# Transformer layer: windowed attention, gated delta rule and product-key experts

A Trainium2 kernel in raw Bass, and a series of changes to it. Each change is traced through the code, then its result is given.

The kernel runs eight blocks of 128 tokens in a `Fori` loop on each of the five engines. The sync engine streams 23 weight chunks per block through the two `chunk` buffers. The tensor engine projects, scores and accumulates in PSUM banks, the scalar engine evacuates banks and evaluates table functions, the vector engine does the elementwise work and the top-k searches, and the GpSimd engine issues 128 gathers of expert rows per block, one row per token each, into an eight-slot `ring`. Engines are ordered only by semaphores: a `Signal` counts a fixed number of increments per block, and `at(n, k)` gives the threshold for the k-th increment of block `n`. Inside one engine, `then` and `first` wait for an instruction's own completion before the next one starts.

## The inputs

The reference program's inputs, by name, type and shape:

~~~text
x: float32 [1, 1024, 1024]
positions: int32 [1, 1024]
w_in: float32 [1024, 2824]
attn_sinks: float32 [8]
conv_w: float32 [4, 1536]
a_log: float32 [4]
dt_bias: float32 [4]
dn_norm_g: float32 [128]
w_out: float32 [1024, 1024]
ln1_g: float32 [1024]
ln1_b: float32 [1024]
peer_w_query: float32 [1024, 2048]
peer_sub_keys: float32 [8, 2, 128, 128]
peer_u: float32 [16384, 1024]
peer_v: float32 [16384, 1024]
ln2_g: float32 [1024]
ln2_b: float32 [1024]
~~~

## The kernel

This version passes the check below. Parts that the changes do not touch are left out, as marked.

~~~python
import math
from contextlib import ExitStack
import numpy as np
import concourse.bass as bass
from concourse import mybir
from concourse.alu_op_type import AluOpType as ALU
ACT = mybir.ActivationFunctionType
AX = mybir.AxisListType
F32, I32, U32 = mybir.dt.float32, mybir.dt.int32, mybir.dt.uint32
P = 128
SEQ, D = 1024, 1024
NB = SEQ // P
KT = D // P
HEADS, KV, HD = 8, 2, 64
GROUP = HEADS // KV
HALF = HD // 2
DH, DK = 4, 128
CHUNK = 64
TAPS = 4
PH, KEYS, TOPK = 8, 128, 16
LISTS = 2 * PH
SLOTS = PH * TOPK
ALPHA = 2.0 ** 0.25
LN_EPS, RMS_EPS, L2_EPS = 1e-5, 1e-6, 1e-6
NEG = -1e30
LOWEST = -3e38
W = 256
IN_CHUNKS = (HEADS * HD + 2 * KV * HD + 4 * DH * DK) // W
OUT_CHUNKS = D // W
Q_CHUNKS = LISTS * P // W
CHUNKS = IN_CHUNKS + OUT_CHUNKS + Q_CHUNKS
RING = 8
GROUPED = 4
DIAGS = 4
TWO_PI = (6.28125, 2029.0 / 2 ** 20, 2 * math.pi - 6.28125 - 2029.0 / 2 ** 20)
CONSTS = {}
# ... lines 37 to 42 left out
CONST_COLS = _at
def constants():
# ... lines 45 to 57 left out
        "freq": row(np.float32(10000.0) ** (-np.arange(HALF, dtype=np.float32) / np.float32(HALF))),
        "eps_ln": full(LN_EPS), "eps_rms": full(RMS_EPS), "eps_l2": full(L2_EPS),
        "ln_qscale": full(math.log(DK ** -0.5)),
    }
    return np.concatenate([np.asarray(parts[k], np.float32) for k in CONSTS], axis=1)
class Signal:
    def __init__(self, sem, per_block):
        self.sem, self.per_block = sem, per_block
    def at(self, n, k):
        return self.sem, n * self.per_block + k
def build(nc, io):
    ctx = ExitStack()
    with ctx:
        def sb(name, cols, dt=F32, parts=P):
            return ctx.enter_context(nc.sbuf_tensor(name, [parts, cols], dt))
        def sem(name):
            return ctx.enter_context(nc.semaphore(name))
        def signal(name, per_block=1):
            return Signal(sem(name), per_block)
        bank = [ctx.enter_context(nc.psum_tensor(f"bank{i}", [P, 512], F32)) for i in range(6)]
        expert_sum = [ctx.enter_context(nc.psum_tensor(f"expert_sum{i}", [P, 512], F32)) for i in range(2)]
        const = sb("const", CONST_COLS)
        C = {k: const[:, a:b] for k, (a, b) in CONSTS.items()}
        ln1g, ln1b, ln2g, ln2b = (sb(x, D) for x in ("ln1g_sb", "ln1b_sb", "ln2g_sb", "ln2b_sb"))
        w_ba = sb("w_ba", KT * 2 * DH)
        sub_keys = sb("sub_keys", LISTS * KEYS)
        conv_w = sb("conv_w", 3 * DH * TAPS)
# ... lines 85 to 112 left out
        def tile(i, k=1):
            return arena[:, i * 512:(i + k) * 512]
        def by_head(ap, h=DH):
            return ap.rearrange("p (h c) -> p h c", h=h)
        def col(i, k=1):
            return small[:, i:i + k]
        def over_cols(ap, k):
            return ap.unsqueeze(2).to_broadcast([P, ap.shape[1], k])
        def over_heads(ap, h):
            return ap.unsqueeze(1).to_broadcast([P, h, ap.shape[1]])
        S_BETA, S_EB, S_AX, S_NX, S_MN, S_SP, S_G, S_GC, S_GL, S_EGC, S_BG, S_KD = (4 * i for i in range(12))
        S_MAX, S_NMAX, S_SUM, S_SNK, S_DEN, S_RIN = (48 + 8 * i for i in range(6))
        S_SS, S_VE, S_LN, S_R, S_T = (96 + 4 * i for i in range(5))
        S_BN, S_MV, S_RS = 120, 132, 136
        S_GM, S_GS, S_GR = 160, 168, 176
        S_RT = 184
        setup_in = sem("setup_in")
        passed = sem("passed")
        setup_steps = sem("setup_steps")
        state_zero = sem("state_zero")
        angles = sem("angles")
        tables = sem("tables")
        neg_a_ready = sem("neg_a_ready")
        xT_in = signal("xT_in", 16)
        x_loaded = signal("x_loaded", 16)
        chunk_in = [signal(f"chunk_in{i}", 16 * ((CHUNKS + 1 - i) // 2)) for i in range(2)]
        chunk_used = signal("chunk_used", CHUNKS)
        att_copied = signal("att_copied", 2)
        conv_copied = signal("conv_copied", 3)
        z_copied = signal("z_copied", 1)
        roped = signal("roped", 2)
        att_T = signal("att_T", 2)
        att_Tc = signal("att_Tc", 3)
        scored = signal("scored", 4)
        masked = signal("masked", 4)
        neg_max = signal("neg_max", 1)
        probs = signal("probs", 9)
        probs_T = signal("probs_T", 4)
        probs_Tc = signal("probs_Tc", 4)
        att_o = signal("att_o", 1)
        att_kept = signal("att_kept", 1)
        att_out = signal("att_out", 1)
        tap0 = signal("tap0", 3 * DH)
        conv_step = signal("conv_step", 3 * DH * (TAPS - 1))
        conv_tail = signal("conv_tail", 1)
        silu_done = signal("silu_done", 2)
        squares = signal("squares", 1)
        norms = signal("norms", 2)
        inv_norms = signal("inv_norms", 1)
        qk_normed = signal("qk_normed", 1)
        gate_pre = signal("gate_pre", 1)
# ... lines 164 to 185 left out
        solved = signal("solved", 2)
        solved_copied = signal("solved_copied", 2)
        w_state = signal("w_state", 2)
        v_new = signal("v_new", 2)
        o_done = signal("o_done", 2)
        kv_done = signal("kv_done", 2)
        state_new = signal("state_new", 2)
        o_copied = signal("o_copied", 2)
        o_squares = signal("o_squares", 1)
        o_ms = signal("o_ms", 1)
        root = signal("root", 3)
        dn_out = signal("dn_out", 1)
        o_T = signal("o_T", 2)
        o_Tc = signal("o_Tc", 2)
        residual = signal("residual", 1)
        var_ready = signal("var_ready", 2)
        x1_ready = signal("x1_ready", 1)
        x1_T = signal("x1_T", 2)
        x1_Tc = signal("x1_Tc", 2)
        queries_c = signal("queries_c", 4)
        key_scores = signal("key_scores", 4)
        key_scores_c = signal("key_scores_c", 4)
        best_sub = signal("best_sub", 1)
        best_exp = signal("best_exp", 1)
        chosen = signal("chosen", 2)
        gathered = [signal(f"gathered{i}", 16 * SLOTS // RING) for i in range(RING)]
        dotted = signal("dotted", SLOTS)
        gelued = signal("gelued", SLOTS // GROUPED)
        weighted = signal("weighted", SLOTS // GROUPED)
        diag_ready = signal("diag_ready", SLOTS)
        added = signal("added", SLOTS)
        out_ready = signal("out_ready", 1)
        stored = signal("stored", 16)
        DVE_STEPS, ACT_STEPS = 131, 7
        dve_done = signal("dve_done", DVE_STEPS)
        act_done = signal("act_done", ACT_STEPS)
        conv3 = conv_in[:, :].rearrange("p (t c) -> p t c", t=3 * DH)
        convo = conv[:, :].rearrange("p (t c) -> p t c", t=3 * DH)
        keysT = k_keys[:, :].rearrange("p (g c) -> p g c", g=KV)
        vrows = v_rows[:, :].rearrange("p (s c) -> p s c", s=2)
        ring3 = ring[:, :].rearrange("p (r c) -> p r c", r=RING)
        A_ROT, A_T = 16, 18
        A_QT = 21
        A_P, A_PT = 0, 4
        A_ATT = 14
        att = arena[:, A_ATT * 512:(A_ATT + 2) * 512]
        A_SQ = 23
        (A_UG, A_EG, A_DD, A_DI, A_DT, A_A, A_NT, A_E32, A_E64, A_R, A_N2, A_N2T, A_N4, A_N4T, A_N8,
         A_Z, A_TT, A_KBG, A_KDEC, A_VB, A_QKT, A_QDT, A_U, A_WT, A_VN) = range(25)
        A_N, A_O = A_UG, A_DD
        A_QP, A_S, A_CAND, A_HOT, A_BEST = 0, 4, 8, 12, 16
        best = [arena[:, (A_BEST * 512 + i * LISTS * TOPK):(A_BEST * 512 + (i + 1) * LISTS * TOPK)] for i in range(3)]
        best_v, best_i, best_if = best[0], best[1].bitcast(U32), best[2]
        top = [arena[:, (A_BEST + 2) * 512 + i * SLOTS:(A_BEST + 2) * 512 + (i + 1) * SLOTS] for i in range(5)]
        top_v, top_p, pos_hi, pos_lo, pos_u = top[0], top[1].bitcast(U32), top[2], top[3], top[4].bitcast(U32)
        rot = arena[:, A_ROT * 512:A_ROT * 512 + 640].rearrange("p (h c) -> p h c", c=HD)
        rtmp = [arena[:, A_T * 512 + 320 * i:A_T * 512 + 320 * (i + 1)].rearrange("p (h c) -> p h c", c=HALF)
                for i in range(4)]
        positions_in = arena[:, 0:NB].bitcast(I32)
        block = ctx.enter_context(nc.Block())
        setup = 16 * 13
        def alone(eng):
            eng.sem_inc(passed, 1)
        @block.sync
        def _(sp):
            for dst, src in ((const, io["consts"]), (w_ba, io["w_ba"]), (sub_keys, io["sub_keys"]),
                             (conv_w, io["conv_w"])):
                sp.dma_start(dst[:, :], src).then_inc(setup_in, 16)
            sp.dma_start(positions_in, io["positions"]).then_inc(setup_in, 16)
            for dst, src in ((ln1g, "ln1_g"), (ln1b, "ln1_b"), (ln2g, "ln2_g"), (ln2b, "ln2_b"), (neg_a, "a_log"),
                             (dt_b, "dt_bias"), (norm_g, "dn_norm_g"), (sinks, "attn_sinks")):
                sp.dma_start(dst[:, :], io[src].partition_broadcast(P)).then_inc(setup_in, 16)
            with sp.Fori(0, NB) as n:
                sp.wait_ge(*chunk_used.at(n, 0))
                alone(sp)
                sp.dma_start(xT[:, :], io["xT"][bass.ds(n, 1), :, :].rearrange("n p c -> (n p) c")).then_inc(xT_in.sem, 16)
                sp.wait_ge(*residual.at(n, 0))
                alone(sp)
                sp.dma_start(x_in[:, :], io["x"][bass.ds(n, 1), :, :].rearrange("n p c -> (n p) c")).then_inc(x_loaded.sem, 16)
                for c in range(CHUNKS):
                    sp.wait_ge(*chunk_used.at(n, max(c - 1, 0)))
                    alone(sp)
                    sp.dma_start(chunk[c % 2][:, :], io["weights"][c]).then_inc(chunk_in[c % 2].sem, 16)
            sp.wait_ge(*stored.at(NB, 0))
        @block.gpsimd
        def _(pool):
            with pool.Fori(0, NB) as n:
                pool.wait_ge(*chosen.at(n, 1))
                for j in range(SLOTS):
                    pool.wait_ge(*added.at(n, max(j - RING + 1, 0)))
                    alone(pool)
                    pool.indirect_dma_start(
                        out=ring[:, (j % RING) * 2 * D:(j % RING + 1) * 2 * D], out_offset=None, in_=io["uv"],
                        in_offset=bass.IndirectOffsetOnAxis(ap=expert[:, j:j + 1], axis=0),
                    ).then_inc(gathered[j % RING].sem, 16)
        @block.tensor
        def _(pe):
            ident = C["ident"]
            xTv = xT[:, :].rearrange("p (k c) -> p k c", k=KT)
            oTv = oT[:, :].rearrange("p (k c) -> p k c", k=KT)
            ch = [c[:, :].rearrange("p (k c) -> p k c", k=KT) for c in chunk]
            ba = w_ba[:, :].rearrange("p (k c) -> p k c", k=KT)
            sk = sub_keys[:, :].rearrange("p (l c) -> p l c", l=LISTS)
            def use_chunk(n, c):
                pe.wait_ge(*chunk_in[c % 2].at(n, 16 * (c // 2 + 1)))
                return ch[c % 2]
            def tokens_out(n, c, out, act):
                w = use_chunk(n, c)
                for k in range(KT):
                    mm = pe.matmul(out, act[:, k, :], w[:, k, :], start=(k == 0), stop=(k == KT - 1))
                mm.then_inc(chunk_used.sem, 1)
            def channels_out(n, c, outs, act):
                w = use_chunk(n, c)
                for i, out in enumerate(outs):
                    for k in range(KT):
                        mm = pe.matmul(out, w[:, k, i * P:(i + 1) * P], act[:, k, :], start=(k == 0), stop=(k == KT - 1))
                mm.then_inc(chunk_used.sem, 1)
            def each_head(out, lhsT, rhs):
                for h in range(DH):
                    hs = slice(h * P, (h + 1) * P)
                    mm = pe.matmul(out[:, hs], lhsT[:, hs], rhs[:, hs], start=True, stop=True)
                return mm
            def turn_each(out, in_, k=4, parts=P):
                for h in range(k):
                    mm = pe.transpose(out[:, h * P:(h + 1) * P], in_[:, h * P:(h + 1) * P], ident)
                return mm
            pe.wait_ge(setup_in, setup)
            with pe.Fori(0, NB) as n:
                pe.wait_ge(*xT_in.at(n, 16))
                pe.wait_ge(*key_scores_c.at(n, 0))
                tokens_out(n, 0, bank[0][:, 0:W], xTv)
                tokens_out(n, 1, bank[0][:, W:2 * W], xTv)
                for k in range(KT):
                    pe.matmul(bank[1][:, W:W + 2 * DH], xTv[:, k, :], ba[:, k, :], start=(k == 0), stop=(k == KT - 1))
                tokens_out(n, 2, bank[1][:, 0:W], xTv)
                for t in range(3):
                    for i in range(2):
                        channels_out(n, 3 + 2 * t + i, [bank[3 + t][:, (2 * i + j) * P:(2 * i + j + 1) * P] for j in range(2)], xTv)
                tokens_out(n, 9, bank[2][:, 0:W], xTv)
                tokens_out(n, 10, bank[2][:, W:2 * W], xTv)
                pe.wait_ge(*roped.at(n, 2))
                pe.wait_ge(*att_copied.at(n, 2))
                alone(pe)
                for h in range(HEADS):
                    mm = pe.transpose(bank[h // 4][0:HD, (h % 4) * P:(h % 4 + 1) * P], rot[:, h, :], ident)
                mm.then_inc(att_T.sem, 1)
                pe.wait_ge(*z_copied.at(n, 1))
                alone(pe)
                for g in range(KV):
                    mm = pe.transpose(bank[2][0:HD, g * P:(g + 1) * P], rot[:, HEADS + g, :], ident)
                mm.then_inc(att_T.sem, 1)
                pe.wait_ge(*att_Tc.at(n, 3))
                pe.wait_ge(*conv_copied.at(n, 3))
                for h in range(HEADS):
                    mm = pe.matmul(bank[2 + h // 2][:, (h % 2) * 2 * P:(h % 2 + 1) * 2 * P],
                                   arena[0:HD, A_QT * 512 + h * P:A_QT * 512 + (h + 1) * P], keysT[:, h // GROUP, :],
                                   start=True, stop=True)
                    if h % 2:
                        mm.then_inc(scored.sem, 1)
                pe.wait_ge(*masked.at(n, 4))
                for h in range(HEADS):
# ... lines 347 to 351 left out
                    if h % 2:
                        mm.then_inc(probs_T.sem, 1)
                for h in range(HEADS):
                    if h % 2 == 0:
                        pe.wait_ge(*probs_Tc.at(n, h // 2 + 1))
                    g = h // GROUP
                    for s in range(2):
                        i = 2 * h + s
                        mm = pe.matmul(bank[4][:, h * HD:(h + 1) * HD], arena[:, A_PT * 512 + i * P:A_PT * 512 + (i + 1) * P],
                                       vrows[:, s, g * HD:(g + 1) * HD], start=(s == 0), stop=(s == 1))
                mm.then_inc(att_o.sem, 1)
                pe.wait_ge(*squares.at(n, 1))
                for i in range(2):
# ... lines 365 to 411 left out
                for c, (bw, bo, bk) in enumerate(((3, 2, 4), (5, 0, 1))):
                    rows = slice(c * CHUNK, (c + 1) * CHUNK)
                    if c == 0:
                        pe.wait_ge(*state_new.at(n, 0))
                    else:
                        pe.wait_ge(*state_new.at(n, 1))
                    each_head(bank[bw], tile(A_WT), state[:, :]).then_inc(w_state.sem, 1)
                    pe.wait_ge(*v_new.at(n, c + 1))
                    for h in range(DH):
                        hs = slice(h * P, (h + 1) * P)
                        mm = pe.matmul(bank[bk][:, hs], tile(A_KDEC)[rows, hs], tile(A_VN)[rows, hs], start=True, stop=True)
                    mm.then_inc(kv_done.sem, 1)
                    for h in range(DH):
                        hs = slice(h * P, (h + 1) * P)
                        pe.matmul(bank[bo][:, hs], tile(A_QDT)[:, hs], state[:, hs], start=True, stop=False)
                        mm = pe.matmul(bank[bo][:, hs], tile(A_QKT)[rows, hs], tile(A_VN)[rows, hs], start=False, stop=True)
                    mm.then_inc(o_done.sem, 1)
                pe.wait_ge(*dn_out.at(n, 1))
                for i in range(2):
# ... lines 431 to 441 left out
                for i, b in enumerate((5, 0, 1, 2)):
# ... lines 443 to 445 left out
                    for j in range(4):
                        l = 4 * i + j
                        mm = pe.matmul(bank[b][:, j * P:(j + 1) * P], arena[:, A_QP * 512 + l * P:A_QP * 512 + (l + 1) * P],
                                       sk[:, l, :], start=True, stop=True)
                    mm.then_inc(key_scores.sem, 1)
                pe.wait_ge(*out_ready.at(n, 0))
                for j in range(SLOTS):
                    pe.wait_ge(*gathered[j % RING].at(n, 16 * (j // RING + 1)))
                    pe.wait_ge(*diag_ready.at(n, j + 1))
                    for i in range(2):
                        mm = pe.matmul(expert_sum[i][:, :], diag[:, (j % DIAGS) * P:(j % DIAGS + 1) * P],
                                       ring3[:, j % RING, D + i * 512:D + (i + 1) * 512],
                                       start=(j == 0), stop=(j == SLOTS - 1))
                    mm.then_inc(added.sem, 1)
        @block.scalar
        def _(act):
            steps = [0]
            def then(n, ins):
                steps[0] += 1
                ins.then_inc(act_done.sem, 1)
                act.wait_ge(*act_done.at(n, steps[0]))
            def rsqrt_start(n, out, in_, eps):
                then(n, act.activation(out, in_, ACT.Ln, bias=eps))
                act.activation(out, out, ACT.Exp, scale=-0.5).then_inc(root.sem, 1)
            act.wait_ge(setup_in, setup)
            act.activation(neg_a[:, :], neg_a[:, :], ACT.Exp).then_inc(neg_a_ready, 1)
            act.wait_ge(angles, 1)
            act.activation(sin[:, :], sin[:, :], ACT.Sin).then_inc(tables, 1)
            act.activation(cos[:, :], cos[:, :], ACT.Sin).then_inc(tables, 1)
            with act.Fori(0, NB) as n:
                act.wait_ge(*chunk_used.at(n, 2))
                act.copy(att[:, 0:512], bank[0][:, :]).then_inc(att_copied.sem, 1)
                act.wait_ge(*chunk_used.at(n, 3))
                act.copy(att[:, 512:776], bank[1][:, 0:264]).then_inc(att_copied.sem, 1)
                act.wait_ge(*conv_tail.at(n, 0))
                act.wait_ge(state_zero, 1)
                for t in range(3):
                    act.wait_ge(*chunk_used.at(n, 5 + 2 * t))
                    act.copy(conv3[:, DH * t:DH * (t + 1), TAPS - 1:TAPS - 1 + P], by_head(bank[3 + t][:, :])).then_inc(conv_copied.sem, 1)
                act.wait_ge(*chunk_used.at(n, IN_CHUNKS))
                act.copy(z[:, :], bank[2][:, :]).then_inc(z_copied.sem, 1)
                act.wait_ge(*gate_pre.at(n, 1))
                act.activation(col(S_EB, DH), att[:, 768:772], ACT.Exp, scale=-1.0)
                then(n, act.activation(col(S_SP, DH), col(S_MN, DH), ACT.Exp))
                act.activation(col(S_SP, DH), col(S_SP, DH), ACT.Ln, bias=1.0).then_inc(gate_exp.sem, 2)
                act.wait_ge(*att_T.at(n, 1))
                for i in range(2):
                    act.copy(arena[0:HD, (A_QT + i) * 512:(A_QT + i + 1) * 512], bank[i][0:HD, :]).then_inc(att_Tc.sem, 1)
                act.wait_ge(*att_T.at(n, 2))
                act.wait_ge(*att_kept.at(n, 0))
                act.copy(keysT[:, :, P:2 * P], by_head(bank[2][0:HD, 0:2 * P], KV)).then_inc(att_Tc.sem, 1)
                act.wait_ge(*conv_copied.at(n, 3))
# ... lines 498 to 512 left out
                act.copy(keysT[:, :, 0:P], keysT[:, :, P:2 * P])
                act.copy(vrows[:, 0, :], vrows[:, 1, :]).then_inc(att_kept.sem, 1)
                act.wait_ge(*norms.at(n, 2))
                for i in range(2):
# ... lines 517 to 548 left out
                act.wait_ge(*var_ready.at(n, 1))
                rsqrt_start(n, col(S_RT), col(S_MV + 1), C["eps_ln"])
                for i, b in enumerate((5, 0)):
                    act.wait_ge(*x1_T.at(n, i + 1))
                    act.copy(oT[:, i * 512:(i + 1) * 512], bank[b][:, :]).then_inc(x1_Tc.sem, 1)
                for i in range(4):
                    act.wait_ge(*chunk_used.at(n, IN_CHUNKS + OUT_CHUNKS + 2 * (i + 1)))
                    act.copy(tile(A_QP + i), bank[1 + i][:, :]).then_inc(queries_c.sem, 1)
                for i, b in enumerate((5, 0, 1, 2)):
                    act.wait_ge(*key_scores.at(n, i + 1))
                    act.copy(tile(A_S + i), bank[b][:, :]).then_inc(key_scores_c.sem, 1)
                act.wait_ge(*best_sub.at(n, 1))
                act.activation(gate[:, :], gate[:, :], ACT.Exp).then_inc(best_exp.sem, 1)
                for q in range(SLOTS // GROUPED):
                    s = slice(q * GROUPED, (q + 1) * GROUPED)
                    act.wait_ge(*dotted.at(n, (q + 1) * GROUPED))
                    act.activation(h_raw[:, s], h_raw[:, s], ACT.Gelu).then_inc(gelued.sem, 1)
                    act.wait_ge(*weighted.at(n, q + 1))
                    for j in range(q * GROUPED, (q + 1) * GROUPED):
                        act.wait_ge(*added.at(n, max(j - DIAGS + 1, 0)))
                        act.activation(diag[:, (j % DIAGS) * P:(j % DIAGS + 1) * P], C["ident"], ACT.Copy,
                                       scale=h_w[:, j:j + 1]).then_inc(diag_ready.sem, 1)
                act.wait_ge(*var_ready.at(n, 2))
                rsqrt_start(n, col(S_RT), col(S_MV + 1), C["eps_ln"])
                act.wait_ge(*out_ready.at(n, 1))
                act.dma_start(io["out"][bass.ds(n, 1), :, :].rearrange("n p c -> (n p) c"), o_cat[:, :]).then_inc(stored.sem, 16)
            assert steps[0] == ACT_STEPS, steps
        @block.vector
        def _(dve):
            steps = [0]
            setup_step = setup_steps
            def then(n, ins):
                steps[0] += 1
                ins.then_inc(dve_done.sem, 1)
                dve.wait_ge(*dve_done.at(n, steps[0]))
            count = [0]
            def first(ins):
                count[0] += 1
                ins.then_inc(setup_step, 1)
                dve.wait_ge(setup_step, count[0])
            tt, ts, stt = dve.tensor_tensor, dve.tensor_scalar, dve.scalar_tensor_tensor
            first(dve.memset(state[:, :], 0.0))
            dve.memset(k_keys[:, :], 0.0)
            dve.memset(v_rows[:, :], 0.0)
            dve.memset(conv_in[:, :], 0.0).then_inc(state_zero, 1)
            dve.wait_ge(setup_in, setup)
            first(dve.tensor_copy(mask[:, P:2 * P], C["band"][:, P:2 * P]))
            first(dve.memset(mask[:, 0:P], NEG))
            pos = small[:, 0:NB]
            c3 = lambda t: t[:, :].rearrange("p (n c) -> p n c", n=NB)
            turns_i = arena[:, 512:512 + NB * HALF].bitcast(I32)
            turns = arena[:, 1024:1024 + NB * HALF]
            over = arena[:, 1536:1536 + NB * HALF]
            first(dve.tensor_copy(pos, positions_in))
            first(tt(c3(sin), over_cols(pos, HALF), over_heads(C["freq"], NB), ALU.mult))
            first(ts(turns, sin[:, :], 1.0 / (2 * math.pi), None, ALU.mult))
            first(dve.tensor_copy(turns_i, turns))
            first(dve.tensor_copy(turns, turns_i))
            for part in TWO_PI:
                first(stt(out=sin[:, :], in0=turns, scalar=-part, in1=sin[:, :], op0=ALU.mult, op1=ALU.add))
            def wrap(t):
                for op, edge, shift in ((ALU.is_gt, math.pi, -2 * math.pi), (ALU.is_lt, -math.pi, 2 * math.pi)):
                    first(ts(over, t[:, :], edge, shift, op, ALU.mult))
                    first(tt(t[:, :], t[:, :], over, ALU.add))
# ... lines 613 to 617 left out
            dve.wait_ge(neg_a_ready, 1)
            first(ts(neg_a[:, :], neg_a[:, :], -1.0, None, ALU.mult))
            dve.wait_ge(tables, 2)
            def refine(n, y, v, eps, t, k):
                then(n, tt(t, y, y, ALU.mult))
                then(n, stt(out=t, in0=v, scalar=eps, in1=t, op0=ALU.add, op1=ALU.mult))
                then(n, ts(t, t, -0.5, 1.5, ALU.mult, ALU.add))
                then(n, tt(y, y, t, ALU.mult))
            def layer_norm(n, x, g, b, out, which, last):
                bn = small[:, S_BN:S_BN + 12].rearrange("p (a c) -> p a c", a=2)
                for i in range(2):
                    ins = dve.bn_stats(bn[:, i, :], x[:, i * 512:(i + 1) * 512])
                then(n, ins)
                alone(dve)
                dve.bn_aggr(col(S_MV, 2), small[:, S_BN:S_BN + 12]).then_inc(var_ready.sem, 1)
                dve.wait_ge(*root.at(n, which))
                refine(n, col(S_RT), col(S_MV + 1), LN_EPS, col(S_RT + 1), 1)
                then(n, ts(x[:, :], x[:, :], col(S_MV), col(S_RT), ALU.subtract, ALU.mult))
                then(n, tt(x[:, :], x[:, :], g[:, :], ALU.mult))
                last(tt(out[:, :], x[:, :], b[:, :], ALU.add))
            with dve.Fori(0, NB) as n:
# ... lines 639 to 651 left out
                tt(rot[:, :, HALF:HD], rtmp[2], rtmp[3], ALU.add).then_inc(roped.sem, 1)
                dve.wait_ge(*att_kept.at(n, 0))
                then(n, dve.tensor_copy(vrows[:, 1, :], att[:, 640:768]))
                dve.wait_ge(*gate_exp.at(n, 2))
# ... lines 656 to 668 left out
                dve.wait_ge(*conv_step.at(n, 3 * DH * (TAPS - 1)))
                dve.tensor_copy(conv3[:, :, 0:TAPS - 1], conv3[:, :, P:P + TAPS - 1]).then_inc(conv_tail.sem, 1)
                for i in range(4):
                    dve.wait_ge(*scored.at(n, i + 1))
# ... lines 673 to 684 left out
                dve.wait_ge(*att_o.at(n, 1))
                dve.wait_ge(*stored.at(n, 0))
                tt(o_cat[:, 0:512].rearrange("p (h c) -> p h c", h=HEADS), bank[4][:, :].rearrange("p (h c) -> p h c", h=HEADS),
                   over_cols(col(S_RIN, HEADS), HD), ALU.mult).then_inc(att_out.sem, 1)
# ... lines 689 to 732 left out
                for c, (bw, bk) in enumerate(((3, 4), (5, 1))):
# ... lines 734 to 739 left out
                    for h in range(DH):
                        hs = slice(h * P, (h + 1) * P)
                        ins = stt(out=state[:, hs], in0=state[:, hs], scalar=tile(A_EG)[:, h * P + last:h * P + last + 1],
                                  in1=bank[bk][:, hs], op0=ALU.mult, op1=ALU.add)
                    ins.then_inc(state_new.sem, 1)
                dve.wait_ge(*o_copied.at(n, 2))
                then(n, tt(tile(A_DI), tile(A_O), tile(A_O), ALU.mult))
# ... lines 747 to 750 left out
                then(n, tt(tile(A_O), tile(A_O), z[:, :], ALU.mult))
                dve.wait_ge(*root.at(n, 1))
                refine(n, col(S_RT, DH), col(S_SS, DH), RMS_EPS, col(S_RT + 4, DH), DH)
                tt(by_head(o_cat[:, 512:1024]), by_head(tile(A_O)), over_cols(col(S_RT, DH), P), ALU.mult).then_inc(dn_out.sem, 1)
                dve.wait_ge(*x_loaded.at(n, 16))
                for i in range(2):
                    dve.wait_ge(*chunk_used.at(n, IN_CHUNKS + 2 * (i + 1)))
                    ins = stt(out=x1[:, i * 512:(i + 1) * 512], in0=x_in[:, i * 512:(i + 1) * 512], scalar=ALPHA,
                              in1=bank[3 + i][:, :], op0=ALU.mult, op1=ALU.add)
                ins.then_inc(residual.sem, 1)
                dve.wait_ge(*residual.at(n, 1))
                layer_norm(n, x1, ln1g, ln1b, x1, 2, lambda ins: ins.then_inc(x1_ready.sem, 1))
                for l in range(LISTS):
                    if l % 4 == 0:
                        dve.wait_ge(*key_scores_c.at(n, l // 4 + 1))
                    s = arena[:, A_S * 512 + l * KEYS:A_S * 512 + (l + 1) * KEYS]
                    a, b = slice(l * TOPK, l * TOPK + 8), slice(l * TOPK + 8, (l + 1) * TOPK)
                    alone(dve)
                    then(n, dve.max(best_v[:, a], s))
                    alone(dve)
                    dve.max_index(best_i[:, a], best_v[:, a], s)
                    then(n, dve.match_replace(s, best_v[:, a], s, LOWEST))
                    alone(dve)
                    then(n, dve.max(best_v[:, b], s))
                    alone(dve)
                    ins = dve.max_index(best_i[:, b], best_v[:, b], s)
                then(n, ins)
                then(n, dve.tensor_copy(best_if[:, :], best_i[:, :]))
                bv = best_v[:, :].rearrange("p (h s k) -> p h s k", s=2, k=TOPK)
                bi = best_if[:, :].rearrange("p (h s k) -> p h s k", s=2, k=TOPK)
                cube = [P, PH, TOPK, TOPK]
# ... lines 782 to 784 left out
                    ins = tt(cd.rearrange("p (a b) -> p a b", a=TOPK), bv[:, h, 0, :].unsqueeze(2).to_broadcast([P, TOPK, TOPK]),
                             bv[:, h, 1, :].unsqueeze(1).to_broadcast([P, TOPK, TOPK]), ALU.add)
                then(n, ins)
                for h in range(PH):
                    cd = arena[:, A_CAND * 512 + h * 256:A_CAND * 512 + (h + 1) * 256]
                    a, b = slice(h * TOPK, h * TOPK + 8), slice(h * TOPK + 8, (h + 1) * TOPK)
                    alone(dve)
                    then(n, dve.max(top_v[:, a], cd))
                    alone(dve)
                    dve.max_index(top_p[:, a], top_v[:, a], cd)
                    then(n, dve.match_replace(cd, top_v[:, a], cd, LOWEST))
                    alone(dve)
                    then(n, dve.max(top_v[:, b], cd))
                    alone(dve)
                    ins = dve.max_index(top_p[:, b], top_v[:, b], cd)
                then(n, ins)
                tv = top_v[:, :].rearrange("p (h k) -> p h k", h=PH)
                gt = gate[:, :].rearrange("p (h k) -> p h k", h=PH)
                tt(gt, tv, tv[:, :, 0:1].to_broadcast([P, PH, TOPK]), ALU.subtract).then_inc(best_sub.sem, 1)
                then(n, ts(pos_u[:, :], top_p[:, :], 4, None, ALU.logical_shift_right))
# ... lines 805 to 823 left out
                for q in range(SLOTS // GROUPED):
# ... lines 825 to 830 left out
                    tt(h_w[:, s], h_raw[:, s], gate[:, s], ALU.mult).then_inc(weighted.sem, 1)
                dve.wait_ge(*added.at(n, SLOTS))
                for i in range(2):
                    ins = stt(out=x1[:, i * 512:(i + 1) * 512], in0=x1[:, i * 512:(i + 1) * 512], scalar=ALPHA,
                              in1=expert_sum[i][:, :], op0=ALU.mult, op1=ALU.add)
                then(n, ins)
                layer_norm(n, x1, ln2g, ln2b, o_cat, 3, lambda ins: ins.then_inc(out_ready.sem, 1))
            assert steps[0] == DVE_STEPS, steps
def chunked(w):
    d, m = w.shape
    return np.ascontiguousarray(w.reshape(d // P, P, m // W, W).transpose(2, 1, 0, 3)).reshape(m // W, P, -1)
def by_partition(a):
    return np.ascontiguousarray(a.reshape(-1, P, a.shape[1]).transpose(1, 0, 2)).reshape(P, -1)
def kernel(**inputs):
# ... lines 845 to 867 left out
    io = {k: nc.dram_tensor(f"in_{k}", v.shape, mybir.dt.from_np(v.dtype), kind="ExternalInput").ap() for k, v in arrays.items()}
    io["out"] = nc.dram_tensor("out_0", (NB, P, D), F32, kind="ExternalOutput").ap()
# ... lines 870 to 873 left out
~~~

## The check

Each version is built for the chip and then run in the instruction-level simulator with its race detector on. The run must end, and the outputs must be finite and agree with the reference within bounds. A version can fail by a data race (a PSUM bank conflict among them), a semaphore race, a deadlock, NaN or inf, wrong values, a read of memory that it has not written, or a refusal by the build. The simulator fills memory that was never written with NaN and refuses most reads of bytes that still belong to an earlier tile.

## Change 1, to the kernel above

~~~diff
--- before.py
+++ after.py
@@ -264,8 +264,8 @@
                 sp.dma_start(x_in[:, :], io["x"][bass.ds(n, 1), :, :].rearrange("n p c -> (n p) c")).then_inc(x_loaded.sem, 16)
                 for c in range(CHUNKS):
                     sp.wait_ge(*chunk_used.at(n, max(c - 1, 0)))
-                    alone(sp)
                     sp.dma_start(chunk[c % 2][:, :], io["weights"][c]).then_inc(chunk_in[c % 2].sem, 16)
+                sp.wait_ge(*stored.at(n, 0))
             sp.wait_ge(*stored.at(NB, 0))
         @block.gpsimd
         def _(pool):
@@ -273,7 +273,6 @@
                 pool.wait_ge(*chosen.at(n, 1))
                 for j in range(SLOTS):
                     pool.wait_ge(*added.at(n, max(j - RING + 1, 0)))
-                    alone(pool)
                     pool.indirect_dma_start(
                         out=ring[:, (j % RING) * 2 * D:(j % RING + 1) * 2 * D], out_offset=None, in_=io["uv"],
                         in_offset=bass.IndirectOffsetOnAxis(ap=expert[:, j:j + 1], axis=0),
~~~

The change drops the `passed` increments before the weight-chunk loads and the expert gathers, and makes the sync engine wait on `stored.at(n, 0)` after each block's chunk loads. Two things are to be checked: whether the loads into `chunk` and the gathers into `ring` still start only after their `chunk_used` and `added` waits, and whether `stored.at(n, 0)` is always reached without needing later work from the sync engine.

Both waits stand on the engine that issues the transfer, and a DMA's semaphore wait is held by the issuing sequencer. Load `c` waits for `n * 23 + max(c - 1, 0)`. It overwrites the buffer of chunk `c - 2`, whose last matmul raises `chunk_used` to `c - 1` within the block; for `c` of 0 and 1 the wait covers all 23 chunks of the previous block. Gather `j` waits for `n * 128 + max(j - 7, 0)`, and `added` counts the matmuls of slot user `j - 8` at exactly `j - 7`. The deleted call only incremented `passed`, so both places keep their order.

`stored.at(n, 0)` is `16 * n`, the count after the stores of blocks 0 to `n - 1`, and 0 in block 0. On reaching it in block `n`, the sync engine has issued every load of blocks 0 to `n`. The store of block `n - 1` ends that block on the scalar engine and needs no load of a later block. The wait is met without further sync work.

Verdict: it passes the check.

Result: the version passed the check.

## Change 2, on top of change 1

This one passes the check and is taken as given; a later change starts from it.

~~~diff
--- before.py
+++ after.py
@@ -127,7 +127,6 @@
         S_GM, S_GS, S_GR = 160, 168, 176
         S_RT = 184
         setup_in = sem("setup_in")
-        passed = sem("passed")
         setup_steps = sem("setup_steps")
         state_zero = sem("state_zero")
         angles = sem("angles")
@@ -244,8 +243,6 @@
         positions_in = arena[:, 0:NB].bitcast(I32)
         block = ctx.enter_context(nc.Block())
         setup = 16 * 13
-        def alone(eng):
-            eng.sem_inc(passed, 1)
         @block.sync
         def _(sp):
             for dst, src in ((const, io["consts"]), (w_ba, io["w_ba"]), (sub_keys, io["sub_keys"]),
@@ -257,10 +254,8 @@
                 sp.dma_start(dst[:, :], io[src].partition_broadcast(P)).then_inc(setup_in, 16)
             with sp.Fori(0, NB) as n:
                 sp.wait_ge(*chunk_used.at(n, 0))
-                alone(sp)
                 sp.dma_start(xT[:, :], io["xT"][bass.ds(n, 1), :, :].rearrange("n p c -> (n p) c")).then_inc(xT_in.sem, 16)
                 sp.wait_ge(*residual.at(n, 0))
-                alone(sp)
                 sp.dma_start(x_in[:, :], io["x"][bass.ds(n, 1), :, :].rearrange("n p c -> (n p) c")).then_inc(x_loaded.sem, 16)
                 for c in range(CHUNKS):
                     sp.wait_ge(*chunk_used.at(n, max(c - 1, 0)))
@@ -324,12 +319,10 @@
                 tokens_out(n, 10, bank[2][:, W:2 * W], xTv)
                 pe.wait_ge(*roped.at(n, 2))
                 pe.wait_ge(*att_copied.at(n, 2))
-                alone(pe)
                 for h in range(HEADS):
                     mm = pe.transpose(bank[h // 4][0:HD, (h % 4) * P:(h % 4 + 1) * P], rot[:, h, :], ident)
                 mm.then_inc(att_T.sem, 1)
                 pe.wait_ge(*z_copied.at(n, 1))
-                alone(pe)
                 for g in range(KV):
                     mm = pe.transpose(bank[2][0:HD, g * P:(g + 1) * P], rot[:, HEADS + g, :], ident)
                 mm.then_inc(att_T.sem, 1)
@@ -627,7 +620,6 @@
                 for i in range(2):
                     ins = dve.bn_stats(bn[:, i, :], x[:, i * 512:(i + 1) * 512])
                 then(n, ins)
-                alone(dve)
                 dve.bn_aggr(col(S_MV, 2), small[:, S_BN:S_BN + 12]).then_inc(var_ready.sem, 1)
                 dve.wait_ge(*root.at(n, which))
                 refine(n, col(S_RT), col(S_MV + 1), LN_EPS, col(S_RT + 1), 1)
@@ -764,14 +756,10 @@
                         dve.wait_ge(*key_scores_c.at(n, l // 4 + 1))
                     s = arena[:, A_S * 512 + l * KEYS:A_S * 512 + (l + 1) * KEYS]
                     a, b = slice(l * TOPK, l * TOPK + 8), slice(l * TOPK + 8, (l + 1) * TOPK)
-                    alone(dve)
                     then(n, dve.max(best_v[:, a], s))
-                    alone(dve)
                     dve.max_index(best_i[:, a], best_v[:, a], s)
                     then(n, dve.match_replace(s, best_v[:, a], s, LOWEST))
-                    alone(dve)
                     then(n, dve.max(best_v[:, b], s))
-                    alone(dve)
                     ins = dve.max_index(best_i[:, b], best_v[:, b], s)
                 then(n, ins)
                 then(n, dve.tensor_copy(best_if[:, :], best_i[:, :]))
@@ -787,14 +775,10 @@
                 for h in range(PH):
                     cd = arena[:, A_CAND * 512 + h * 256:A_CAND * 512 + (h + 1) * 256]
                     a, b = slice(h * TOPK, h * TOPK + 8), slice(h * TOPK + 8, (h + 1) * TOPK)
-                    alone(dve)
                     then(n, dve.max(top_v[:, a], cd))
-                    alone(dve)
                     dve.max_index(top_p[:, a], top_v[:, a], cd)
                     then(n, dve.match_replace(cd, top_v[:, a], cd, LOWEST))
-                    alone(dve)
                     then(n, dve.max(top_v[:, b], cd))
-                    alone(dve)
                     ins = dve.max_index(top_p[:, b], top_v[:, b], cd)
                 then(n, ins)
                 tv = top_v[:, :].rearrange("p (h k) -> p h k", h=PH)
~~~

## Change 3, to the kernel above

~~~diff
--- before.py
+++ after.py
@@ -478,7 +478,6 @@
                 act.wait_ge(*chunk_used.at(n, 3))
                 act.copy(att[:, 512:776], bank[1][:, 0:264]).then_inc(att_copied.sem, 1)
                 act.wait_ge(*conv_tail.at(n, 0))
-                act.wait_ge(state_zero, 1)
                 for t in range(3):
                     act.wait_ge(*chunk_used.at(n, 5 + 2 * t))
                     act.copy(conv3[:, DH * t:DH * (t + 1), TAPS - 1:TAPS - 1 + P], by_head(bank[3 + t][:, :])).then_inc(conv_copied.sem, 1)
@@ -587,10 +586,12 @@
                 ins.then_inc(setup_step, 1)
                 dve.wait_ge(setup_step, count[0])
             tt, ts, stt = dve.tensor_tensor, dve.tensor_scalar, dve.scalar_tensor_tensor
-            first(dve.memset(state[:, :], 0.0))
+            dve.memset(state[:, :], 0.0).then_inc(state_new.sem, 1)
             dve.memset(k_keys[:, :], 0.0)
-            dve.memset(v_rows[:, :], 0.0)
-            dve.memset(conv_in[:, :], 0.0).then_inc(state_zero, 1)
+            dve.memset(v_rows[:, :], 0.0).then_inc(att_kept.sem, 1)
+            dve.memset(conv_in[:, :], 0.0).then_inc(conv_tail.sem, 1)
+            for unused in (residual, out_ready):
+                dve.sem_inc(unused.sem, 1)
             dve.wait_ge(setup_in, setup)
             first(dve.tensor_copy(mask[:, P:2 * P], C["band"][:, P:2 * P]))
             first(dve.memset(mask[:, 0:P], NEG))
~~~

The change adds one setup increment each to `state_new`, `att_kept`, `conv_tail`, `residual` and `out_ready`, and removes the `state_zero` increment and wait and the wait after the `state` memset. Two things are to be checked: whether the first scalar-engine copies into `conv_in` follow its memset, and whether `state_new.at(n, 1)` and `out_ready.at(n, 1)` are reached only after the block's own writes to `state` and `o_cat`.

`conv_tail.at(0, 0)` is 0, so that wait passes without the memset of `conv_in`, and the `state_zero` wait is gone. What still stands ahead of the first copies is `act.wait_ge(angles, 1)` before the loop, in front of the `sin` activation. The outcome does not turn on this place.

`state_new.at(0, 1)` is 1. The memset of `state` now supplies that 1 during setup, although the threshold stands for the vector engine's update of `state` after chunk 0. The tensor engine raises `kv_done` and `o_done` for `c == 0`, finds `state_new` already at 1, and starts `each_head(bank[5], tile(A_WT), state[:, :])` for `c == 1`. Meanwhile the vector engine's four `stt` instructions for chunk 0 rewrite `state` from `bank[4]`. The `o_done` of chunk 0 precedes the new matmuls, so it cannot cover their read.

`out_ready.at(0, 1)` is also met by setup, letting the store read `o_cat` before the last layer norm writes it. That comes later in block 0, so `state` is met first.

Verdict: it fails with a data race.

Result: the version failed with a data race.

~~~text
RaceCondition: Single-core race (core 0)
WRITE(state) without proper synchronization with prior op READ(state) which is PE instruction #300, but this WRITE is only synchronized with PE instructions through #299.
Prior Instruction I-1542 :  PE Matmult wait:S[state_new]>=R[PE_tmp_1496] out=[dt.float32@bank5_set:[[512, 128], [1, 128]]] in=[dt.float32@state_set:[[512, 128], [1, 128]], dt.float32@arena_set+11776:[[12800, 128], [1, 128]]] start_tensor_calc=True stop_tensor_calc=True tile_size=(128, 128) tile_position=(0, 0) 
[cut]
~~~

## Change 4, on top of change 2

~~~diff
--- before.py
+++ after.py
@@ -136,6 +136,7 @@
         x_loaded = signal("x_loaded", 16)
         chunk_in = [signal(f"chunk_in{i}", 16 * ((CHUNKS + 1 - i) // 2)) for i in range(2)]
         chunk_used = signal("chunk_used", CHUNKS)
+        proj_done = signal("proj_done", 6)
         att_copied = signal("att_copied", 2)
         conv_copied = signal("conv_copied", 3)
         z_copied = signal("z_copied", 1)
@@ -196,11 +197,13 @@
         dn_out = signal("dn_out", 1)
         o_T = signal("o_T", 2)
         o_Tc = signal("o_Tc", 2)
+        mixed = signal("mixed", 2)
         residual = signal("residual", 1)
         var_ready = signal("var_ready", 2)
         x1_ready = signal("x1_ready", 1)
         x1_T = signal("x1_T", 2)
         x1_Tc = signal("x1_Tc", 2)
+        queries = signal("queries", 4)
         queries_c = signal("queries_c", 4)
         key_scores = signal("key_scores", 4)
         key_scores_c = signal("key_scores_c", 4)
@@ -253,7 +256,7 @@
                              (dt_b, "dt_bias"), (norm_g, "dn_norm_g"), (sinks, "attn_sinks")):
                 sp.dma_start(dst[:, :], io[src].partition_broadcast(P)).then_inc(setup_in, 16)
             with sp.Fori(0, NB) as n:
-                sp.wait_ge(*chunk_used.at(n, 0))
+                sp.wait_ge(*proj_done.at(n, 0))
                 sp.dma_start(xT[:, :], io["xT"][bass.ds(n, 1), :, :].rearrange("n p c -> (n p) c")).then_inc(xT_in.sem, 16)
                 sp.wait_ge(*residual.at(n, 0))
                 sp.dma_start(x_in[:, :], io["x"][bass.ds(n, 1), :, :].rearrange("n p c -> (n p) c")).then_inc(x_loaded.sem, 16)
@@ -309,14 +312,18 @@
                 pe.wait_ge(*key_scores_c.at(n, 0))
                 tokens_out(n, 0, bank[0][:, 0:W], xTv)
                 tokens_out(n, 1, bank[0][:, W:2 * W], xTv)
+                pe.nop().then_inc(proj_done.sem, 1)
+                tokens_out(n, 2, bank[1][:, 0:W], xTv)
                 for k in range(KT):
-                    pe.matmul(bank[1][:, W:W + 2 * DH], xTv[:, k, :], ba[:, k, :], start=(k == 0), stop=(k == KT - 1))
-                tokens_out(n, 2, bank[1][:, 0:W], xTv)
+                    mm = pe.matmul(bank[1][:, W:W + 2 * DH], xTv[:, k, :], ba[:, k, :], start=(k == 0), stop=(k == KT - 1))
+                mm.then_inc(proj_done.sem, 1)
                 for t in range(3):
                     for i in range(2):
                         channels_out(n, 3 + 2 * t + i, [bank[3 + t][:, (2 * i + j) * P:(2 * i + j + 1) * P] for j in range(2)], xTv)
+                    pe.nop().then_inc(proj_done.sem, 1)
                 tokens_out(n, 9, bank[2][:, 0:W], xTv)
                 tokens_out(n, 10, bank[2][:, W:2 * W], xTv)
+                pe.nop().then_inc(proj_done.sem, 1)
                 pe.wait_ge(*roped.at(n, 2))
                 pe.wait_ge(*att_copied.at(n, 2))
                 for h in range(HEADS):
@@ -465,16 +472,16 @@
             act.activation(sin[:, :], sin[:, :], ACT.Sin).then_inc(tables, 1)
             act.activation(cos[:, :], cos[:, :], ACT.Sin).then_inc(tables, 1)
             with act.Fori(0, NB) as n:
-                act.wait_ge(*chunk_used.at(n, 2))
+                act.wait_ge(*proj_done.at(n, 1))
                 act.copy(att[:, 0:512], bank[0][:, :]).then_inc(att_copied.sem, 1)
-                act.wait_ge(*chunk_used.at(n, 3))
+                act.wait_ge(*proj_done.at(n, 2))
                 act.copy(att[:, 512:776], bank[1][:, 0:264]).then_inc(att_copied.sem, 1)
                 act.wait_ge(*conv_tail.at(n, 0))
                 act.wait_ge(state_zero, 1)
                 for t in range(3):
-                    act.wait_ge(*chunk_used.at(n, 5 + 2 * t))
+                    act.wait_ge(*proj_done.at(n, 3 + t))
                     act.copy(conv3[:, DH * t:DH * (t + 1), TAPS - 1:TAPS - 1 + P], by_head(bank[3 + t][:, :])).then_inc(conv_copied.sem, 1)
-                act.wait_ge(*chunk_used.at(n, IN_CHUNKS))
+                act.wait_ge(*proj_done.at(n, 6))
                 act.copy(z[:, :], bank[2][:, :]).then_inc(z_copied.sem, 1)
                 act.wait_ge(*gate_pre.at(n, 1))
                 act.activation(col(S_EB, DH), att[:, 768:772], ACT.Exp, scale=-1.0)
@@ -544,7 +551,7 @@
                     act.wait_ge(*x1_T.at(n, i + 1))
                     act.copy(oT[:, i * 512:(i + 1) * 512], bank[b][:, :]).then_inc(x1_Tc.sem, 1)
                 for i in range(4):
-                    act.wait_ge(*chunk_used.at(n, IN_CHUNKS + OUT_CHUNKS + 2 * (i + 1)))
+                    act.wait_ge(*queries.at(n, i + 1))
                     act.copy(tile(A_QP + i), bank[1 + i][:, :]).then_inc(queries_c.sem, 1)
                 for i, b in enumerate((5, 0, 1, 2)):
                     act.wait_ge(*key_scores.at(n, i + 1))
@@ -745,7 +752,7 @@
                 tt(by_head(o_cat[:, 512:1024]), by_head(tile(A_O)), over_cols(col(S_RT, DH), P), ALU.mult).then_inc(dn_out.sem, 1)
                 dve.wait_ge(*x_loaded.at(n, 16))
                 for i in range(2):
-                    dve.wait_ge(*chunk_used.at(n, IN_CHUNKS + 2 * (i + 1)))
+                    dve.wait_ge(*mixed.at(n, i + 1))
                     ins = stt(out=x1[:, i * 512:(i + 1) * 512], in0=x_in[:, i * 512:(i + 1) * 512], scalar=ALPHA,
                               in1=bank[3 + i][:, :], op0=ALU.mult, op1=ALU.add)
                 ins.then_inc(residual.sem, 1)
~~~

The change moves several waits from `chunk_used` to new signals `proj_done`, `mixed` and `queries`, issues the `ba` matmuls after chunk 2, and signals `proj_done` from that group's last matmul and from `pe.nop()`. Two things are to be checked: whether each `pe.nop()` increment implies that the matmuls before it have completed, and whether `mixed` and `queries` receive every increment their waits require.

`pe.nop().then_inc(proj_done.sem, 1)` follows the 16 matmuls of chunks 0 and 1 into `bank[0]`, and `act.copy(att[:, 0:512], bank[0][:, :])` now waits for `proj_done.at(0, 1)`, which is 1. The Trainium skill's page "PSUM — Partial Sum Buffer" states that a nop runs on the sequencer, which waits for earlier instructions to be dispatched, not completed. The tensor queue is 64 deep, so the count rises with matmuls still in flight. In the version it starts from, the increment sat on the last matmul and fired on its completion. The copy reads all 512 columns of `bank[0]`, and in block 0 nothing but these matmuls has filled them, so it reads columns not yet written.

`mixed.at(0, 1)` and `queries.at(0, 1)` each ask for 1. Both signals are created by this diff, which adds waits on them and no increment, so the vector engine would stand at `mixed` for good. That lies after `dn_out` in block 0; the copy of `bank[0]` is the scalar engine's first work in the block and is met first.

Verdict: it reads memory that it has not written, or goes out of bounds.

Result: the version read memory that it had not written, or went out of bounds.

~~~text
RuntimeError: Attempt to read data for psum tensor bank0 (id: 1) accessed memory that's partially uninitialized
~~~
